# A change to a kernel

A Trainium2 kernel in raw Bass. Each change is traced through the code before it is run; then its result is given, and at the end why.

## The inputs

From the reference program:

~~~python
D_MODEL = 1024
BATCH = 1
SEQ = 512
DEPTH = 1
MEM_TOKENS = 256
D_FF = 2816
NORM_EPS = 1e-6
GDN_HEADS = 4
GDN_HEAD_DIM = 128
GDN_WIDTH = GDN_HEADS * GDN_HEAD_DIM
GDN_CONV = 4
GDN_CHUNK = 64
MOBA_HEADS = 4
MOBA_HEAD_DIM = 64
MOBA_WIDTH = MOBA_HEADS * MOBA_HEAD_DIM
MOBA_BLOCK = 256
MOBA_TOPK = 3
MOBA_Q_BLOCK = 128
MEM_HEADS = 4
MEM_HEAD_DIM = 64
MEM_WIDTH = MEM_HEADS * MEM_HEAD_DIM
D_MIX = GDN_WIDTH + MOBA_WIDTH + MEM_WIDTH
IN_SPLITS = (GDN_WIDTH, GDN_WIDTH, GDN_WIDTH, GDN_WIDTH, GDN_HEADS, GDN_HEADS,
             MOBA_WIDTH, MOBA_WIDTH, MOBA_WIDTH, MEM_WIDTH)
kernel_name = "hymba_gdn_moba_macaron_layer"
_drawn_inputs = setup_inputs
def setup_inputs(seed: int = 0) -> dict:
    key = jax.random.key(seed)
    ks = jax.random.split(key, 24)
    f32 = jnp.float32
    L = DEPTH
    d_in = sum(IN_SPLITS)
    def dense(k, fan_in, fan_out):
        return jax.random.normal(k, (L, fan_in, fan_out), f32) * fan_in ** -0.5
    def gain(k, n):
        return 1.0 + 0.02 * jax.random.normal(k, (L, n), f32)
    dt = jnp.exp(jax.random.uniform(ks[8], (L, GDN_HEADS), f32, math.log(1e-3), math.log(1e-1)))
    return {
        "x": jax.random.normal(ks[0], (BATCH, SEQ, D_MODEL), f32),
        "mem": jax.random.normal(ks[1], (BATCH, MEM_TOKENS, D_MODEL), f32),
        "ffn1_norm": gain(ks[2], D_MODEL),
        "ffn1_w_gate": dense(ks[3], D_MODEL, D_FF),
        "ffn1_w_up": dense(ks[4], D_MODEL, D_FF),
        "ffn1_w_down": dense(ks[5], D_FF, D_MODEL),
        "mix_norm": gain(ks[6], D_MODEL),
        "w_in": dense(ks[7], D_MODEL, d_in),
        "gdn_conv_w": jax.random.normal(ks[9], (L, GDN_CONV, 3 * GDN_WIDTH), f32) * GDN_CONV ** -0.5,
        "gdn_a_log": jnp.log(jax.random.uniform(ks[10], (L, GDN_HEADS), f32, 1.0, 16.0)),
        "gdn_dt_bias": dt + jnp.log(-jnp.expm1(-dt)),
        "gdn_out_norm": gain(ks[11], GDN_HEAD_DIM),
        "moba_q_norm": gain(ks[12], MOBA_HEAD_DIM),
        "moba_k_norm": gain(ks[13], MOBA_HEAD_DIM),
        "mem_norm": gain(ks[14], D_MODEL),
        "w_mem_kv": dense(ks[15], D_MODEL, 2 * MEM_WIDTH),
        "mem_q_norm": gain(ks[16], MEM_HEAD_DIM),
        "mem_k_norm": gain(ks[17], MEM_HEAD_DIM),
        "w_out": dense(ks[18], D_MIX, D_MODEL),
        "ffn2_norm": gain(ks[19], D_MODEL),
        "ffn2_w_gate": dense(ks[20], D_MODEL, D_FF),
        "ffn2_w_up": dense(ks[21], D_MODEL, D_FF),
        "ffn2_w_down": dense(ks[22], D_FF, D_MODEL),
    }
def setup_inputs(seed=0):
    import zlib
    import numpy as np
    out = dict(_drawn_inputs(seed))
    spreads = {}
    factors = {'ffn1_norm': 5.773,
     'mix_norm': 4.022,
     'gdn_out_norm': 20.352,
     'moba_q_norm': 196.241,
     'moba_k_norm': 144.86,
     'mem_norm': 32.981,
     'mem_q_norm': 27.458,
     'mem_k_norm': 33.616,
     'ffn2_norm': 34.517}
    for name, (base, spread) in spreads.items():
        noise = np.random.default_rng([zlib.crc32(name.encode()), seed]).standard_normal(out[name].shape)
        drawn = base * np.exp(spread * noise) if base else spread * noise
        out[name] = __import__('jax').numpy.asarray(drawn.astype(out[name].dtype))
    for name, factor in factors.items():
        out[name] = (out[name] * factor).astype(out[name].dtype)
    return out
~~~

## The kernel

This version passes the check below. Parts that the changes do not touch are left out, as marked.

~~~python
from contextlib import ExitStack
import concourse.bass as bass
from concourse import mybir
F32 = mybir.dt.float32
F32R = mybir.dt.float32r
ALU = mybir.AluOpType
ACT = mybir.ActivationFunctionType
AX = mybir.AxisListType
P = 128
T = 512
NC_ = T // P
D = 1024
KD = D // P
M = 256
MC = M // P
FG = 2816 // 256
H = 4
DH = 64
EPS = 1e-6
SCALE = DH ** -0.5
LEVELS = 7
SLOPES = [2.0 ** (-8.0 * (h + 1) / H) for h in range(H)]
U_MEM = 0
U_FFN = [2, 2 + 3 * FG + 12 + 4]
U_IN = 2 + 3 * FG
U_OUT = U_IN + 12
UNITS = U_FFN[1] + 3 * FG
RAW = 2
RING = 3
C_ID, C_UP, C_ONE, C_NEG, C_LEV = 0, P, 2 * P, 3 * P, 4 * P
C_REL = C_LEV + LEVELS * P
C_SEL = C_REL + T
C_N = C_SEL + 2
S_G1, S_GM, S_G2, S_GMEM = 0, KD, 2 * KD, 3 * KD
S_CONV = 4 * KD
S_OG = S_CONV + 12 * 4
S_MQ, S_MK, S_CQ, S_CK = S_OG + 1, S_OG + 2, S_OG + 3, S_OG + 4
S_ALOG = S_OG + 5
S_DT = S_ALOG + H
S_N = S_DT + H
def build(nc, stream, x_in, mem_in, ab_in, small_in, const_in, out):
    with ExitStack() as ctx:
        arena_bytes = 208 * 1024
        arena = ctx.enter_context(nc.sbuf_tensor("arena", [P, (arena_bytes - 600) // 4], F32))
# ... lines 45 to 54 left out
        def sem(name):
            return ctx.enter_context(nc.semaphore(name))
# ... lines 57 to 59 left out
        raw, _, _ = place("raw", [P, RAW, 2048])
        whi, whi_at, _ = place("whi", [P, RING, 2048], F32R)
        wlo, wlo_at, _ = place("wlo", [P, RING, 2048], F32R)
        rbc, _, _ = place("rbc", [P, T])
        cst, _, _ = place("cst", [P, C_N])
        small, _, _ = place("small", [P, S_N])
        abr, _, _ = place("abr", [P, KD, 8])
        abhi, _, _ = place("abhi", [P, KD, 8], F32R)
        ablo, _, _ = place("ablo", [P, KD, 8], F32R)
        rtm, _, _ = place("rtm", [P, 3, NC_])
        rmem, _, _ = place("rmem", [P, MC])
        msq_, _, _ = place("stat_mean", [P, 48])
# ... lines 72 to 76 left out
        rmk, _, _ = place("rmk", [P, 2, MC, 2])
# ... lines 78 to 90 left out
        ck, _, _ = place("ck", [P, 2, M])
# ... lines 92 to 118 left out
        sqx, _, sqx_end = place("sqx", [P, KD, T], at=z_at)
# ... lines 120 to 122 left out
        memsq, _, nxt2 = place("memsq", [P, KD, M], at=mid)
        mksq, _, _ = place("mksq", [P, 2, M], at=nxt2)
# ... lines 125 to 127 left out
        x_hi, x_lo, x_sq = (ahi, ahi, ahi2), (alo, alo, alo2), (sqx, sqx, sqx2)
# ... lines 129 to 131 left out
        psum = [ctx.enter_context(nc.psum_tensor(f"bank{i}", [P, T], F32)) for i in range(8)]
        ident, upper = cst[:, C_ID:C_ID + P], cst[:, C_UP:C_UP + P]
        ones, negmask = cst[:, C_ONE:C_ONE + P], cst[:, C_NEG:C_NEG + P]
        headsel = cst[:, C_SEL:C_SEL + 2]
        def level(l):
            return cst[:, C_LEV + l * P:C_LEV + (l + 1) * P]
        def over_heads(ap):
            return ap.unsqueeze(1).broadcast_to([P, H, P])
        def heads(bank):
            return psum[bank][:, :].rearrange("p (h t) -> p h t", h=H)
        def col(c):
            return small[:, c:c + 1]
        (G_A, G_B, G_NEG, G_EXP, G_LN, G_G, G_EB, G_BETA, G_GC, G_GL, G_GT, G_EG, G_EGL, G_ET,
         G_RKB, G_SR) = range(16)
        def gate(n, m=1):
            return gates[:, n:n + m, :]
        def gate_hc(n):
            return gates[:, n, :].rearrange("p (h c) -> p h c", h=H)
        def gcol(n, h, c):
            return gates[:, n, h * NC_ + c:h * NC_ + c + 1]
        cst_in, small_sem, ab_sem, out_done = (sem(n) for n in ("cst_in", "small_sem", "ab_sem", "out_done"))
        mem_sems = [sem(f"mem_in{i}") for i in range(2)]
        x_sem = [sem(f"x_in{i}") for i in range(4)]
        raw_in = [sem(f"raw_in{i}") for i in range(RAW)]
        w_hi, w_lo, w_used = sem("w_hi"), sem("w_lo"), sem("w_used")
        dve_chain, act_chain = sem("dve_chain"), sem("act_chain")
        ab_hi, ab_lo = sem("ab_hi"), sem("ab_lo")
        mem_hi, mem_lo, mem_sq, mem_sum, mem_stat = (
            sem(n) for n in ("mem_hi", "mem_lo", "mem_sq", "mem_sum", "mem_stat"))
        ck_ps, cv_ps, rm_ready, rmbc_ps, rmbc_sb = (
            sem(n) for n in ("ck_ps", "cv_ps", "rm_ready", "rmbc_ps", "rmbc_sb"))
        ck_raw, ck_sq, ck_stat, rmk_ready, ckbc_ps, ck_ready = (
            sem(n) for n in ("ck_raw", "ck_sq", "ck_stat", "rmk_ready", "ckbc_ps", "ck_ready"))
        mean_ready, root_ready = sem("mean_ready"), sem("root_ready")
        a_hi, a_lo, sq_ready, stat_done = sem("a_hi"), sem("a_lo"), sem("sq_ready"), sem("stat_done")
        rtm_ready, rbc_ps, r_ready = sem("rtm_ready"), sem("rbc_ps"), sem("r_ready")
        gate_done, gate_scaled, silu_done, up_done = (
            sem(n) for n in ("gate_done", "gate_scaled", "silu_done", "up_done"))
        silu_scaled, h_done, h_hi, h_lo = sem("silu_scaled"), sem("h_done"), sem("h_hi"), sem("h_lo")
# ... lines 171 to 193 left out
        def wslice(parts, u, k, c0, n, width):
            s = u % RING
            return parts[:, s, k * width + c0:k * width + c0 + n]
        LAST = LEVELS - 1
        def n_x(pair, l, j):
            return 2 * (LEVELS * pair + l) + j
        def n_t(pair, l, j):
            return 2 * (LEVELS * pair + l - 1) + j
        def n_y(pair, l, j):
            return 2 * (LAST * pair + l - 1) + j
        PREP_BANKS = [(3, 4, 5, 6), (4, 5, 6, 7)]
        INV_BANKS = [((3, 4), (5, 6)), ((4, 5), (6, 7))]
        def in_bank(q):
            return q % 4 if q < 16 else (q - 16) % 3
        A_PREP, A_LEVEL0, A_LEVEL, A_SCAN = 0, 4, 5, 19
        jobs = [(kind, h, c) for c in range(NC_) for kind in ("moba", "mem") for h in range(H)]
        NJ = len(jobs)
        JC = 2 * H
        block = ctx.enter_context(nc.Block())
        @block.sync
        def _(sp):
            sp.dma_start(small[:], small_in).then_inc(small_sem, 16)
            for i in range(2):
                sp.dma_start(memx[:, 4 * i:4 * i + 4, :], mem_in[:, 4 * i:4 * i + 4, :]).then_inc(mem_sems[i], 16)
            sp.dma_start(raw[:, 0, :], stream[0:1, :, :].rearrange("o p n -> (o p) n")).then_inc(raw_in[0], 16)
            sp.dma_start(cst[:], const_in).then_inc(cst_in, 16)
            sp.dma_start(raw[:, 1, :], stream[1:2, :, :].rearrange("o p n -> (o p) n")).then_inc(raw_in[1], 16)
            for i in range(4):
                sp.dma_start(x[:, 2 * i:2 * i + 2, :], x_in[:, 2 * i:2 * i + 2, :]).then_inc(x_sem[i], 16)
            sp.dma_start(abr[:], ab_in).then_inc(ab_sem, 16)
            with sp.Fori(1, UNITS // RAW) as i:
                for s in range(RAW):
                    sp.wait_ge(w_lo, RAW * i + (s + 1 - RAW))
                    sp.dma_start(raw[:, s, :], stream[bass.ds(i * RAW + s, 1), :, :].rearrange("o p n -> (o p) n")
                                 ).then_inc(raw_in[s], 16)
            for d in range(KD):
                sp.wait_ge(x_added, 2 * KD * FG - KD + d + 1)
                sp.dma_start(out[:, d, :], x[:, d, :]).then_inc(out_done, 16)
            sp.wait_ge(out_done, 16 * KD)
        @block.gpsimd
        def _(pool):
            period = RAW * RING
            MIX = U_IN // period * period + period
            MIX_END = (U_OUT + 2) // period * period + period
            def split(u, count):
                pool.wait_ge(w_hi, count + 1)
                nc.gpsimd.tensor_tensor(wlo[:, u % RING, :], raw[:, u % RAW, :],
                                        whi[:, u % RING, :].bitcast(F32), ALU.subtract).then_inc(w_lo, 1)
            pool.wait_ge(w_lo, 1)
            for s in range(1, period):
                split(s, s)
            with pool.Fori(1, MIX // period) as i:
                for s in range(period):
                    split(s, i * period + s)
            def masks(pair, l):
                for j in range(2):
                    if l == 0:
                        pool.wait_ge(at_ready, 4 * (2 * pair + j + 1))
                        if pair == 1:
                            pool.wait_ge(w_used, U_OUT)
                    elif l == 1:
                        pool.wait_ge(bt_ps, 2 * pair + j + 1)
                    else:
                        pool.wait_ge(y_ps, n_y(pair, l - 1, j) + 1)
                    nc.gpsimd.tensor_tensor(bm[pair][:, j, :, :], at_[:, j, :, :], over_heads(level(l)),
                                            ALU.mult).then_inc(b_ready, 1)
            pool.wait_ge(cst_in, 16)
            for u in range(MIX, U_IN + 12):
                split(u, u)
            for l in range(LEVELS):
# ... lines 264 to 275 left out
        def _(act):
            A = nc.scalar
            def weight_hi(u, count=None, loads=None):
                count = u if count is None else count
                loads = u // RAW if loads is None else loads
                act.wait_ge(raw_in[u % RAW], loads * 16 + 16)
                if not (isinstance(count, int) and count < RING):
                    act.wait_ge(w_used, count + (1 - RING))
                A.activation(whi[:, u % RING, :], raw[:, u % RAW, :], ACT.Copy).then_inc(w_hi, 1)
            def sqrt(n, width):
                act.wait_ge(mean_ready, n + 1)
                A.activation(root[:, 0:width], msq_[:, 0:width], ACT.Sqrt).then_inc(root_ready, 1)
            def x_parts(stage, gain, ready, unit=None):
                for d in range(KD):
                    if d == 3 and unit is not None:
                        weight_hi(unit)
                    ready(d)
                    A.activation(x_hi[stage][:, d, :], x[:, d, :], ACT.Copy, scale=col(gain + d)).then_inc(a_hi, 1)
                    A.activation(x_sq[stage][:, d, :], x[:, d, :], ACT.Square).then_inc(sq_ready, 1)
            act.wait_ge(small_sem, 16)
            for k in range(KD):
                act.wait_ge(mem_sems[k // 4], 16)
                A.activation(memhi[:, k, :], memx[:, k, :], ACT.Copy, scale=col(S_GMEM + k)).then_inc(mem_hi, 1)
            weight_hi(0)
            A.activation(memsq[:, :, :], memx[:, :, :], ACT.Square).then_inc(mem_sq, 1)
            weight_hi(1)
            sqrt(0, MC)
            x_parts(0, S_G1, lambda d: act.wait_ge(x_sem[d // 2], 16))
            weight_hi(2)
            weight_hi(3)
            act.wait_ge(rmbc_ps, 1)
            A.activation(rbc[:, 0:M], psum[2][:, 0:M], ACT.Copy).then_inc(rmbc_sb, 1)
            act.wait_ge(ck_raw, 2)
            A.activation(mksq[:, :, :], ck[:, :, :], ACT.Square).then_inc(ck_sq, 1)
            act.wait_ge(ab_sem, 16)
            A.activation(abhi[:], abr[:], ACT.Copy).then_inc(ab_hi, 1)
            sqrt(1, NC_)
            weight_hi(4)
            sqrt(2, 4 * MC)
            def ffn_last(f, units):
                n0, u0 = 2 * FG * f, U_FFN[f]
                i = FG - 1
                for a in range(2):
                    act.wait_ge(gate_scaled, 2 * i + (n0 + a + 1))
                    A.activation(gbuf[:, a, :], gbuf[:, a, :], ACT.Silu).then_inc(silu_done, 1)
                act.wait_ge(w_used, 3 * i + (u0 - 1))
                for a in range(2):
                    act.wait_ge(h_done, 2 * i + (n0 + a + 1))
                    A.activation(hhi[:, a, :], gbuf[:, a, :], ACT.Copy).then_inc(h_hi, 1)
                for u in units:
                    weight_hi(u)
            def ffn_pair(f, j):
                n0, u0 = 2 * FG * f, U_FFN[f]
                for b in range(2):
# ... lines 330 to 332 left out
                    def hi(m):
                        v = u0 + 3 * b + m
                        weight_hi(v, 6 * j + v, 3 * j + v // RAW)
                    act.wait_ge(w_used, 6 * j + (u0 + 3 * b - 1))
                    for a in range(2):
                        act.wait_ge(h_done, 4 * j + (n0 + 2 * b + a + 1))
                        A.activation(hhi[:, 2 * b + a, :], gbuf[:, a, :], ACT.Copy).then_inc(h_hi, 1)
                    hi(3)
                    hi(4)
# ... lines 342 to 344 left out
            ffn_last(0, (U_IN, U_IN + 1))
            x_parts(1, S_GM, lambda d: act.wait_ge(x_added, KD * (FG - 1) + d + 1))
            for n in range(9):
                weight_hi(U_IN + n + 2)
# ... lines 349 to 378 left out
            def prep_decay(c):
                g = PREP_BANKS[c // 2][0]
                act.wait_ge(dpre, c + 1)
                A.activation(dec[:], dec[:], ACT.Exp).then_inc(dexp, 1)
                A.activation(heads(g), heads(g), ACT.Exp).then_inc(eg_ready, 1)
# ... lines 384 to 392 left out
            def level_copy(pair, l, j):
                t, y = INV_BANKS[pair][j]
                act.wait_ge(xt_ps, n_t(pair, l, j) + 1)
                A.activation(xt[:, 2 * pair + j, :, :], heads(t), ACT.Copy).then_inc(xt_sb, 1)
                if l <= LAST:
                    act.wait_ge(y_ps, n_y(pair, l, j) + 1)
                    A.activation(ysb[pair][:, j, :, :], heads(y), ACT.Copy).then_inc(y_sb, 1)
# ... lines 400 to 477 left out
            for h in range(H):
                act.wait_ge(y_tm, h + 1)
                if h == 0:
                    act.wait_ge(exp_done, NJ)
                A.activation(ahi[:, h, :], qkv[:, 8 + h, :], ACT.Copy).then_inc(y_hi, 1)
            weight_hi(U_OUT + 3)
            weight_hi(U_OUT + 4)
            x_parts(2, S_G2, lambda d: act.wait_ge(xo_added, d + 1), U_OUT + 5)
            weight_hi(U_FFN[1] + 2)
            sqrt(7, NC_)
# ... lines 488 to 491 left out
        def _(dve):
            V = nc.vector
            links = [0]
            def link(ins):
                links[0] += 1
                ins.then_inc(dve_chain, 1)
                dve.wait_ge(dve_chain, links[0])
            def mean(n, src, dst, scale):
                V.tensor_scalar(dst, src, scale, EPS, ALU.mult, ALU.add).then_inc(mean_ready, 1)
                dve.wait_ge(mean_ready, n + 1)
            def rsqrt(n, width, dst, done):
                m, y, t, i0 = msq_[:, 0:width], root[:, 0:width], newt[:, 0:width], inv0[:, 0:width]
                dve.wait_ge(root_ready, n + 1)
                link(V.reciprocal(i0, y))
                link(V.scalar_tensor_tensor(out=t, in0=m, scalar=-0.5, in1=i0, op0=ALU.mult, op1=ALU.mult))
                link(V.tensor_tensor(t, t, i0, ALU.mult))
                V.scalar_tensor_tensor(out=dst, in0=t, scalar=1.5, in1=i0, op0=ALU.add,
                                       op1=ALU.mult).then_inc(done, 1)
            def x_low(stage, gain, d):
                dve.wait_ge(a_hi, KD * stage + d + 1)
                V.scalar_tensor_tensor(out=x_lo[stage][:, d, :], in0=x[:, d, :], scalar=col(gain + d),
                                       in1=x_hi[stage][:, d, :].bitcast(F32), op0=ALU.mult,
                                       op1=ALU.subtract).then_inc(a_lo, 1)
            def sum_tiles(sq, done):
                link(V.tensor_tensor(sq[:, 0:4, :], sq[:, 0:4, :], sq[:, 4:8, :], ALU.add))
                link(V.tensor_tensor(sq[:, 0:2, :], sq[:, 0:2, :], sq[:, 2:4, :], ALU.add))
                V.tensor_tensor(sq[:, 0, :], sq[:, 0, :], sq[:, 1, :], ALU.add).then_inc(done, 1)
            def x_stat(stage, n):
                dve.wait_ge(sq_ready, KD * (stage + 1))
                sum_tiles(x_sq[stage], sum_ready)
                dve.wait_ge(stat_done, stage + 1)
                mean(n, psum[4][:, 0:NC_], msq_[:, 0:NC_], 1.0 / D)
                rsqrt(n, NC_, rtm[:, stage, :], rtm_ready)
                dve.wait_ge(rbc_ps, stage + 1)
                V.tensor_copy(rbc[:], psum[5][:]).then_inc(r_ready, 1)
                dve.wait_ge(r_ready, stage + 1)
            dve.wait_ge(small_sem, 16)
            V.tensor_tensor(gain_qk[:, 0:1], col(S_MQ), col(S_MK), ALU.mult).then_inc(dve_chain, 1)
            V.tensor_tensor(gain_qk[:, 1:2], col(S_CQ), col(S_CK), ALU.mult).then_inc(dve_chain, 1)
            links[0] += 2
            dve.wait_ge(dve_chain, links[0])
            for k in range(KD):
                dve.wait_ge(mem_hi, k + 1)
                V.scalar_tensor_tensor(out=memlo[:, k, :], in0=memx[:, k, :], scalar=col(S_GMEM + k),
                                       in1=memhi[:, k, :].bitcast(F32), op0=ALU.mult,
                                       op1=ALU.subtract).then_inc(mem_lo, 1)
            dve.wait_ge(w_hi, 1)
            V.tensor_tensor(wlo[:, 0, :], raw[:, 0, :], whi[:, 0, :].bitcast(F32), ALU.subtract).then_inc(w_lo, 1)
            dve.wait_ge(mem_sq, 1)
            sum_tiles(memsq, mem_sum)
            dve.wait_ge(mem_stat, 1)
            mean(0, psum[3][:, 0:MC], msq_[:, 0:MC], 1.0 / D)
            rsqrt(0, MC, rmem[:, :], rm_ready)
            dve.wait_ge(rm_ready, 1)
            for d in range(KD):
                x_low(0, S_G1, d)
            for c in range(MC):
                dve.wait_ge(cv_ps, c + 1)
                V.tensor_scalar(cv[:, c, :], psum[6 + c][:, 0:M], rmem[:, c:c + 1], None,
                                ALU.mult).then_inc(dve_chain, 1)
                links[0] += 1
            dve.wait_ge(ck_ps, 2)
            dve.wait_ge(rmbc_sb, 1)
            for j in range(2):
                V.tensor_tensor(ck[:, j, :], psum[4 + j][:, 0:M], rbc[:, 0:M], ALU.mult).then_inc(ck_raw, 1)
            dve.wait_ge(ab_hi, 1)
            V.tensor_tensor(ablo[:], abr[:], abhi[:].bitcast(F32), ALU.subtract).then_inc(ab_lo, 1)
            def ck_finish():
                dve.wait_ge(ckbc_ps, 1)
                dve.wait_ge(ck_raw, 2)
                V.scalar_tensor_tensor(out=ck[:].rearrange("p j t -> p (j t)"), in0=psum[7][:],
                                       scalar=gain_qk[:, 1:2], in1=ck[:].rearrange("p j t -> p (j t)"),
                                       op0=ALU.mult, op1=ALU.mult).then_inc(ck_ready, 1)
            def ffn_hidden(n_of):
                for a in range(2):
                    dve.wait_ge(gate_done, n_of(a) + 1)
                    if not (isinstance(n_of(a), int) and n_of(a) < 2):
                        dve.wait_ge(h_hi, n_of(a) + (-1))
                        dve.wait_ge(h_lo, n_of(a) + (-1))
                    V.tensor_tensor(gbuf[:, a, :], psum[a][:], rbc[:], ALU.mult).then_inc(gate_scaled, 1)
                for a in range(2):
                    dve.wait_ge(silu_done, n_of(a) + 1)
                    V.tensor_tensor(gbuf[:, a, :], gbuf[:, a, :], rbc[:], ALU.mult).then_inc(silu_scaled, 1)
                for a in range(2):
                    dve.wait_ge(up_done, n_of(a) + 1)
                    dve.wait_ge(silu_scaled, n_of(a) + 1)
                    V.tensor_tensor(gbuf[:, a, :], psum[2 + a][:], gbuf[:, a, :], ALU.mult).then_inc(h_done, 1)
            def ffn_low(n_of, b):
                for a in range(2):
                    dve.wait_ge(h_hi, n_of(a) + 1)
                    V.tensor_tensor(hlo[:, 2 * b + a, :], gbuf[:, a, :], hhi[:, 2 * b + a, :].bitcast(F32),
                                    ALU.subtract).then_inc(h_lo, 1)
            def ffn_add(before, d):
                dve.wait_ge(down_done, before + (d + 1))
                V.scalar_tensor_tensor(out=x[:, d, :], in0=psum[4 + d % 4][:], scalar=0.5, in1=x[:, d, :],
                                       op0=ALU.mult, op1=ALU.add).then_inc(x_added, 1)
            def ffn(f):
                n0, d0 = 2 * FG * f, KD * FG * f
                ffn_hidden(lambda a: n0 + a)
                ffn_low(lambda a: n0 + a, 0)
                if f == 0:
                    ck_finish()
                with dve.Fori(0, FG // 2) as j:
                    for b in range(2):
                        n_of = lambda a, b=b: 4 * j + (n0 + 2 * (b + 1) + a)
                        ffn_hidden(n_of)
                        ffn_low(n_of, 1 - b)
                        dve.wait_ge(gate_scaled, 4 * j + (n0 + 2 * b + 4))
                        for d in range(KD):
                            ffn_add(2 * KD * j + (d0 + KD * b), d)
                dve.wait_ge(x_added, d0 + KD * (FG - 1))
            x_stat(0, 1)
            dve.wait_ge(ck_stat, 1)
            mean(2, psum[6][:, 0:4 * MC], msq_[:, 0:4 * MC], 1.0 / DH)
            rsqrt(2, 4 * MC, rmk[:].rearrange("p j c e -> p (j c e)"), rmk_ready)
            ffn(0)
            for d in range(KD):
# ... lines 609 to 611 left out
            x_low(1, S_GM, KD - 1)
            V.memset(cin[:, :, 0:3], 0.0).then_inc(dve_chain, 1)
            links[0] += 1
            x_stat(1, 3)
            dve.wait_ge(dve_chain, links[0])
            def evacuate(q, dst):
                dve.wait_ge(p_done, q + 1)
                V.tensor_tensor(dst, psum[in_bank(q)][:], rbc[:], ALU.mult).then_inc(p_evac, 1)
            def conv(q):
                o, i = cout[:, q % 2, :], cin[:, q % 2, :]
# ... lines 622 to 682 left out
            def mv_evacuate(c):
                dve.wait_ge(p_done, 18 + c + 1)
                V.tensor_scalar(mv[:, c, :], psum[in_bank(18 + c)][:, 0:M], rtm[:, 1, c:c + 1], None,
                                ALU.mult).then_inc(p_evac, 1)
# ... lines 687 to 715 left out
            def level_zero(pair):
                for j in range(2):
                    dve.wait_ge(bt_ps, 2 * pair + j + 1)
                    V.tensor_tensor(xn[pair][:, j, :, :], over_heads(ident), heads(INV_BANKS[pair][j][1]),
                                    ALU.subtract).then_inc(x_upd, 1)
            def level_update(pair, l):
                for j in range(2):
                    x_j = xn[pair][:, j, :, :]
                    dve.wait_ge(xyx_ps, n_y(pair, l, j) + 1)
                    dve.wait_ge(x_upd, n_x(pair, l - 1, j) + 1)
                    V.tensor_tensor(x_j, x_j, heads(INV_BANKS[pair][j][1]), ALU.subtract).then_inc(x_upd, 1)
# ... lines 727 to 828 left out
            for h in range(H):
# ... lines 830 to 834 left out
                if h >= 1:
                    dve.wait_ge(y_hi, h)
                    V.tensor_tensor(alo[:, h - 1, :], qkv[:, 7 + h, :], ahi[:, h - 1, :].bitcast(F32),
                                    ALU.subtract).then_inc(y_lo, 1)
            dve.wait_ge(y_hi, H)
            V.tensor_tensor(alo[:, H - 1, :], qkv[:, 11, :], ahi[:, H - 1, :].bitcast(F32),
                            ALU.subtract).then_inc(y_lo, 1)
            for d in range(KD):
                dve.wait_ge(wo_ps, d + 1)
# ... lines 844 to 852 left out
        def _(pe):
            E = nc.tensor
            def split_product(dst, w, act_, n, last, flip=False, used=0):
                terms = ((w[0], act_[0]), (w[0], act_[1]), (w[1], act_[0]))
                if flip:
                    terms = tuple((b, a) for a, b in terms)
                for i, (a, b) in enumerate(terms):
                    ins = E.matmul(dst, a, b, start=(n == 0 and i == 0), stop=(n == last and i == 2))
                    if used and i == 0:
                        ins.then_inc(w_used, int(used))
                return ins
            def wparts(u, k, c0, n, width):
                return wslice(whi, u, k, c0, n, width), wslice(wlo, u, k, c0, n, width)
            def x_stats(stage):
                pe.wait_ge(sum_ready, stage + 1)
                for c in range(NC_):
                    i = E.matmul(psum[4][:, c:c + 1], x_sq[stage][:, 0, c * P:(c + 1) * P], ones[:, 0:1],
                                 start=True, stop=True)
                    if c == 0:
                        i.then_inc(w_used, 1)
                i.then_inc(stat_done, 1)
            def spread(bank, c0, column):
                return E.matmul(psum[bank][:, c0:c0 + P], column, ident, start=True, stop=True)
            def spread_pair(bank, c0, two, used=False):
                for e in range(2):
                    i = E.matmul(psum[bank][e * DH:(e + 1) * DH, c0:c0 + P], two[:, e:e + 1].broadcast_to([P, DH]),
                                 ident, start=True, stop=True)
                    if used and e == 0:
                        i.then_inc(w_used, 1)
                return i
            def x_spread(stage):
                pe.wait_ge(rtm_ready, stage + 1)
                for c in range(NC_):
                    i = spread(5, c * P, rtm[:, stage, c:c + 1].broadcast_to([P, P]))
                i.then_inc(rbc_ps, 1)
            pe.wait_ge(w_lo, 1)
            for j in range(2):
                for k in range(KD):
                    if j == 0:
                        pe.wait_ge(mem_lo, k + 1)
                    i = split_product(psum[4 + j][:, 0:M], wparts(0, k, j * P, P, 256),
                                      (memhi[:, k, :], memlo[:, k, :]), k, KD - 1)
                i.then_inc(ck_ps, 1)
            pe.wait_ge(cst_in, 16)
            pe.wait_ge(mem_sum, 1)
            for c in range(MC):
                i = E.matmul(psum[3][:, c:c + 1], memsq[:, 0, c * P:(c + 1) * P], ones[:, 0:1],
                             start=True, stop=True)
                if c == 0:
                    i.then_inc(w_used, 1)
            i.then_inc(mem_stat, 1)
            pe.wait_ge(w_lo, 2)
            for c in range(MC):
                for k in range(KD):
                    i = split_product(psum[6 + c][:, 0:M], wparts(1, k, 0, M, 256),
                                      (memhi[:, k, c * P:(c + 1) * P], memlo[:, k, c * P:(c + 1) * P]),
                                      k, KD - 1, flip=True)
                i.then_inc(cv_ps, 1)
            pe.wait_ge(rm_ready, 1)
            for c in range(MC):
                i = spread(2, c * P, rmem[:, c:c + 1].broadcast_to([P, P]))
                if c == 0:
                    i.then_inc(w_used, 1)
            i.then_inc(rmbc_ps, 1)
            def ck_stats():
                pe.wait_ge(ck_sq, 1)
                for j in range(2):
                    for c in range(MC):
                        n = 2 * (j * MC + c)
                        i = E.matmul(psum[6][:, n:n + 2], mksq[:, j, c * P:(c + 1) * P], headsel,
                                     start=True, stop=True)
                i.then_inc(ck_stat, 1)
            def ck_spread():
                pe.wait_ge(rmk_ready, 1)
                for j in range(2):
                    for c in range(MC):
                        i = spread_pair(7, j * M + c * P, rmk[:, j, c, :])
                i.then_inc(ckbc_ps, 1)
            def up_tile(u, a, bank, done, free=None, used=False, stage=0):
                if free is not None:
                    pe.wait_ge(*free)
                for k in range(KD):
                    i = split_product(psum[bank][:], wparts(u, k, a * P, P, 256),
                                      (x_hi[stage][:, k, :], x_lo[stage][:, k, :]), k, KD - 1, used=used and k == 0)
                return i.then_inc(done, 1)
# ... lines 938 to 946 left out
            def ffn(f, stage):
                n0, u0, d0 = 2 * FG * f, U_FFN[f], KD * FG * f
                pe.wait_ge(w_lo, u0 + 1)
                for k in range(KD):
                    pe.wait_ge(a_lo, KD * stage + k + 1)
                    i = split_product(psum[0][:], wparts(u0, k, 0, P, 256),
                                      (x_hi[stage][:, k, :], x_lo[stage][:, k, :]), k, KD - 1,
                                      used=f == 1 and k == 0)
                i.then_inc(gate_done, 1)
                up_tile(u0, 1, 1, gate_done, stage=stage)
                if f == 0:
                    pe.wait_ge(ck_raw, 2)
                x_stats(stage)
                pe.wait_ge(w_lo, u0 + 2)
                if f == 0:
                    pe.wait_ge(rmbc_sb, 1)
                up_tile(u0 + 1, 0, 2, up_done, stage=stage)
                if f == 0:
                    ck_stats()
                x_spread(stage)
                up_tile(u0 + 1, 1, 3, up_done, stage=stage)
                if f == 0:
                    ck_spread()
                with pe.Fori(0, FG // 2) as j:
                    for b in range(2):
                        v = u0 + 2 + 3 * b
                        pe.wait_ge(w_lo, 6 * j + (v + 1))
                        for a in range(2):
                            up_tile(v, a, a, gate_done, (gate_scaled, 4 * j + (n0 + 2 * b + a + 1)), a == 0, stage)
                        pe.wait_ge(w_lo, 6 * j + (v + 2))
                        for a in range(2):
                            up_tile(v + 1, a, 2 + a, up_done, (h_done, 4 * j + (n0 + 2 * b + a + 1)), a == 0,
                                    stage)
                        pe.wait_ge(w_lo, 6 * j + (v + 3))
                        pe.wait_ge(h_lo, 4 * j + (n0 + 2 * b + 2))
                        pe.wait_ge(gate_scaled, 4 * j + (n0 + 2 * b + 4))
                        down(v + 2, b, 2 * KD * j + (d0 + KD * b))
                pe.wait_ge(w_lo, u0 + 3 * FG)
                pe.wait_ge(h_lo, n0 + 2 * FG)
                pe.wait_ge(x_added, d0 + KD * (FG - 1))
                down(u0 + 3 * FG - 1, 0, d0 + KD * (FG - 1))
            ffn(0, 0)
            def in_tile(q, n, a):
                if q >= 4:
                    pe.wait_ge(p_evac, q - 3 if q < 19 else q - 2)
                up_tile(U_IN + n, a, in_bank(q), p_done, used=n >= 2 and a == 0)
            def mv_tile(c):
                q = 18 + c
                pe.wait_ge(p_evac, q - 3 if q < 19 else q - 2)
                for k in range(KD):
                    i = split_product(psum[in_bank(q)][:, 0:M], wparts(U_IN + 9, k, 0, M, 256),
# ... lines 998 to 1098 left out
            def level_turn(pair, l, j):
                pe.wait_ge(x_upd, n_x(pair, l - 1, j) + 1)
                if l >= 2:
                    pe.wait_ge(xt_sb, n_t(pair, l - 1, j) + 1)
                for h in range(H):
                    i = E.transpose(heads(INV_BANKS[pair][j][0])[:, h, :], xn[pair][:, j, h, :], ident)
                i.then_inc(xt_ps, 1)
# ... lines 1106 to 1257 left out
            def out_terms(d, ks, used=0):
                for k in ks:
                    terms = split_product(psum[4 + d % 4][:], wparts(U_OUT + d // 2, k, (d % 2) * P, P, 256),
                                          (ahi[:, k, :], alo[:, k, :]), order.index(k), KD - 1,
                                          used=used if k == order[0] else 0)
                return terms
# ... lines 1264 to 1300 left out
def columns(w, start, n):
    return w[:, start:start + n].reshape(KD, P, n).transpose(1, 0, 2).reshape(P, KD * n)
def kernel(**inputs):
# ... lines 1304 to 1307 left out
    def ffn_units(g, u, d):
        def down(i):
            return d[256 * i:256 * (i + 1)].reshape(2, P, D).transpose(1, 0, 2).reshape(P, 2 * D)
        units = [columns(g, 0, 256), columns(u, 0, 256)]
        for i in range(1, FG):
            units += [columns(g, 256 * i, 256), columns(u, 256 * i, 256), down(i - 1)]
        return units + [down(FG - 1)]
# ... lines 1315 to 1321 left out
    def per_partition(v):
        return v.reshape(-1, P).T
# ... lines 1324 to 1338 left out
    args = [nc.dram_tensor(k, v.shape, F32, kind="ExternalInput").ap() for k, v in arrays.items()]
    args.append(nc.dram_tensor("out", (P, KD, T), F32, kind="ExternalOutput").ap())
# ... lines 1341 to 1344 left out
~~~

## The check

Each version is built for the chip and then run in the instruction-level simulator with its race detector on. The run must end, and the outputs must be finite and agree with the reference within bounds. A version can fail by a data race, a semaphore race, a deadlock, NaN or inf, wrong values, a read of memory that it has not written, or a refusal by the build. The simulator fills memory that was never written with NaN and refuses most reads of bytes that still belong to an earlier tile.

## Change 1, to the kernel above

~~~diff
--- before.py
+++ after.py
@@ -27,6 +27,7 @@
 UNITS = U_FFN[1] + 3 * FG
 RAW = 2
 RING = 3
+EARLY = 3
 C_ID, C_UP, C_ONE, C_NEG, C_LEV = 0, P, 2 * P, 3 * P, 4 * P
 C_REL = C_LEV + LEVELS * P
 C_SEL = C_REL + T
@@ -149,11 +150,14 @@
             return gates[:, n, :].rearrange("p (h c) -> p h c", h=H)
         def gcol(n, h, c):
             return gates[:, n, h * NC_ + c:h * NC_ + c + 1]
-        cst_in, small_sem, ab_sem, out_done = (sem(n) for n in ("cst_in", "small_sem", "ab_sem", "out_done"))
+        cst_in, masks_in, small_sem, ab_sem, out_done = (
+            sem(n) for n in ("cst_in", "masks_in", "small_sem", "ab_sem", "out_done"))
         mem_sems = [sem(f"mem_in{i}") for i in range(2)]
         x_sem = [sem(f"x_in{i}") for i in range(4)]
         raw_in = [sem(f"raw_in{i}") for i in range(RAW)]
         w_hi, w_lo, w_used = sem("w_hi"), sem("w_lo"), sem("w_used")
+        cv_ready = sem("cv_ready")
+        half_in, half_hi, half_lo = sem("half_in"), sem("half_hi"), sem("half_lo")
         dve_chain, act_chain = sem("dve_chain"), sem("act_chain")
         ab_hi, ab_lo = sem("ab_hi"), sem("ab_lo")
         mem_hi, mem_lo, mem_sq, mem_sum, mem_stat = (
@@ -164,6 +168,7 @@
             sem(n) for n in ("ck_raw", "ck_sq", "ck_stat", "rmk_ready", "ckbc_ps", "ck_ready"))
         mean_ready, root_ready = sem("mean_ready"), sem("root_ready")
         a_hi, a_lo, sq_ready, stat_done = sem("a_hi"), sem("a_lo"), sem("sq_ready"), sem("stat_done")
+        sq_pool = sem("sq_pool")
         rtm_ready, rbc_ps, r_ready = sem("rtm_ready"), sem("rbc_ps"), sem("r_ready")
         gate_done, gate_scaled, silu_done, up_done = (
             sem(n) for n in ("gate_done", "gate_scaled", "silu_done", "up_done"))
@@ -201,6 +206,7 @@
             return 2 * (LEVELS * pair + l - 1) + j
         def n_y(pair, l, j):
             return 2 * (LAST * pair + l - 1) + j
+        STAT_BANKS = [(6, 7), (4, 5), (4, 5)]
         PREP_BANKS = [(3, 4, 5, 6), (4, 5, 6, 7)]
         INV_BANKS = [((3, 4), (5, 6)), ((4, 5), (6, 7))]
         def in_bank(q):
@@ -215,13 +221,21 @@
             sp.dma_start(small[:], small_in).then_inc(small_sem, 16)
             for i in range(2):
                 sp.dma_start(memx[:, 4 * i:4 * i + 4, :], mem_in[:, 4 * i:4 * i + 4, :]).then_inc(mem_sems[i], 16)
-            sp.dma_start(raw[:, 0, :], stream[0:1, :, :].rearrange("o p n -> (o p) n")).then_inc(raw_in[0], 16)
-            sp.dma_start(cst[:], const_in).then_inc(cst_in, 16)
+            sp.dma_start(raw[:, 0, 0:1024], stream[0:1, :, 0:1024].rearrange("o p n -> (o p) n")).then_inc(half_in, 16)
+            sp.dma_start(raw[:, 0, 1024:], stream[0:1, :, 1024:].rearrange("o p n -> (o p) n")).then_inc(raw_in[0], 16)
             sp.dma_start(raw[:, 1, :], stream[1:2, :, :].rearrange("o p n -> (o p) n")).then_inc(raw_in[1], 16)
             for i in range(4):
+                if i == 3:
+                    sp.wait_ge(w_lo, 1)
+                    sp.dma_start(raw[:, 0, :], stream[2:3, :, :].rearrange("o p n -> (o p) n")).then_inc(raw_in[0], 16)
                 sp.dma_start(x[:, 2 * i:2 * i + 2, :], x_in[:, 2 * i:2 * i + 2, :]).then_inc(x_sem[i], 16)
+            sp.dma_start(cst[:, 0:C_LEV], const_in[:, 0:C_LEV]).then_inc(cst_in, 16)
+            sp.dma_start(cst[:, C_SEL:C_N], const_in[:, C_SEL:C_N]).then_inc(cst_in, 16)
+            sp.wait_ge(w_lo, 2)
+            sp.dma_start(raw[:, 1, :], stream[3:4, :, :].rearrange("o p n -> (o p) n")).then_inc(raw_in[1], 16)
             sp.dma_start(abr[:], ab_in).then_inc(ab_sem, 16)
-            with sp.Fori(1, UNITS // RAW) as i:
+            sp.dma_start(cst[:, C_LEV:C_SEL], const_in[:, C_LEV:C_SEL]).then_inc(masks_in, 16)
+            with sp.Fori(2, UNITS // RAW) as i:
                 for s in range(RAW):
                     sp.wait_ge(w_lo, RAW * i + (s + 1 - RAW))
                     sp.dma_start(raw[:, s, :], stream[bass.ds(i * RAW + s, 1), :, :].rearrange("o p n -> (o p) n")
@@ -239,8 +253,11 @@
                 pool.wait_ge(w_hi, count + 1)
                 nc.gpsimd.tensor_tensor(wlo[:, u % RING, :], raw[:, u % RAW, :],
                                         whi[:, u % RING, :].bitcast(F32), ALU.subtract).then_inc(w_lo, 1)
-            pool.wait_ge(w_lo, 1)
-            for s in range(1, period):
+            for d in range(4, KD):
+                pool.wait_ge(x_sem[d // 2], 16)
+                nc.gpsimd.tensor_tensor(sqx[:, d, :], x[:, d, :], x[:, d, :], ALU.mult).then_inc(sq_pool, 1)
+            pool.wait_ge(w_lo, EARLY)
+            for s in range(EARLY, period):
                 split(s, s)
             with pool.Fori(1, MIX // period) as i:
                 for s in range(period):
@@ -257,7 +274,7 @@
                         pool.wait_ge(y_ps, n_y(pair, l - 1, j) + 1)
                     nc.gpsimd.tensor_tensor(bm[pair][:, j, :, :], at_[:, j, :, :], over_heads(level(l)),
                                             ALU.mult).then_inc(b_ready, 1)
-            pool.wait_ge(cst_in, 16)
+            pool.wait_ge(masks_in, 16)
             for u in range(MIX, U_IN + 12):
                 split(u, u)
             for l in range(LEVELS):
@@ -290,26 +307,38 @@
                     if d == 3 and unit is not None:
                         weight_hi(unit)
                     ready(d)
-                    A.activation(x_hi[stage][:, d, :], x[:, d, :], ACT.Copy, scale=col(gain + d)).then_inc(a_hi, 1)
-                    A.activation(x_sq[stage][:, d, :], x[:, d, :], ACT.Square).then_inc(sq_ready, 1)
+                    x_high(stage, gain, d)
+                    x_square(stage, d)
             act.wait_ge(small_sem, 16)
             for k in range(KD):
                 act.wait_ge(mem_sems[k // 4], 16)
                 A.activation(memhi[:, k, :], memx[:, k, :], ACT.Copy, scale=col(S_GMEM + k)).then_inc(mem_hi, 1)
-            weight_hi(0)
+            act.wait_ge(half_in, 16)
+            A.activation(whi[:, 0, 0:1024], raw[:, 0, 0:1024], ACT.Copy).then_inc(half_hi, 1)
+            act.wait_ge(raw_in[0], 16)
+            A.activation(whi[:, 0, 1024:], raw[:, 0, 1024:], ACT.Copy).then_inc(w_hi, 1)
+            weight_hi(1)
+            def x_high(stage, gain, d):
+                A.activation(x_hi[stage][:, d, :], x[:, d, :], ACT.Copy, scale=col(gain + d)).then_inc(a_hi, 1)
+            def x_square(stage, d):
+                A.activation(x_sq[stage][:, d, :], x[:, d, :], ACT.Square).then_inc(sq_ready, 1)
+            for d in range(KD):
+                act.wait_ge(x_sem[d // 2], 16)
+                x_high(0, S_G1, d)
+                if d == 5:
+                    weight_hi(2)
             A.activation(memsq[:, :, :], memx[:, :, :], ACT.Square).then_inc(mem_sq, 1)
-            weight_hi(1)
+            weight_hi(3)
+            for d in range(4):
+                x_square(0, d)
             sqrt(0, MC)
-            x_parts(0, S_G1, lambda d: act.wait_ge(x_sem[d // 2], 16))
-            weight_hi(2)
-            weight_hi(3)
             act.wait_ge(rmbc_ps, 1)
-            A.activation(rbc[:, 0:M], psum[2][:, 0:M], ACT.Copy).then_inc(rmbc_sb, 1)
+            A.activation(rbc[:, 0:M], psum[3][:, 0:M], ACT.Copy).then_inc(rmbc_sb, 1)
+            sqrt(1, NC_)
             act.wait_ge(ck_raw, 2)
             A.activation(mksq[:, :, :], ck[:, :, :], ACT.Square).then_inc(ck_sq, 1)
             act.wait_ge(ab_sem, 16)
             A.activation(abhi[:], abr[:], ACT.Copy).then_inc(ab_hi, 1)
-            sqrt(1, NC_)
             weight_hi(4)
             sqrt(2, 4 * MC)
             def ffn_last(f, units):
@@ -517,13 +546,22 @@
                 link(V.tensor_tensor(sq[:, 0:2, :], sq[:, 0:2, :], sq[:, 2:4, :], ALU.add))
                 V.tensor_tensor(sq[:, 0, :], sq[:, 0, :], sq[:, 1, :], ALU.add).then_inc(done, 1)
             def x_stat(stage, n):
-                dve.wait_ge(sq_ready, KD * (stage + 1))
+                dve.wait_ge(sq_ready, KD * stage + (KD if stage else 4))
+                if stage == 0:
+                    dve.wait_ge(sq_pool, 4)
                 sum_tiles(x_sq[stage], sum_ready)
                 dve.wait_ge(stat_done, stage + 1)
-                mean(n, psum[4][:, 0:NC_], msq_[:, 0:NC_], 1.0 / D)
+                mean(n, psum[STAT_BANKS[stage][0]][:, 0:NC_], msq_[:, 0:NC_], 1.0 / D)
                 rsqrt(n, NC_, rtm[:, stage, :], rtm_ready)
+                if stage == 0:
+                    dve.wait_ge(rmbc_sb, 1)
+                    for j in range(2):
+                        V.tensor_tensor(ck[:, j, :], psum[4 + j][:, 0:M], rbc[:, 0:M], ALU.mult).then_inc(ck_raw, 1)
+                    dve.wait_ge(ab_hi, 1)
+                    V.tensor_tensor(ablo[:], abr[:], abhi[:].bitcast(F32), ALU.subtract).then_inc(ab_lo, 1)
+                    dve.wait_ge(ck_raw, 2)
                 dve.wait_ge(rbc_ps, stage + 1)
-                V.tensor_copy(rbc[:], psum[5][:]).then_inc(r_ready, 1)
+                V.tensor_copy(rbc[:], psum[STAT_BANKS[stage][1]][:]).then_inc(r_ready, 1)
                 dve.wait_ge(r_ready, stage + 1)
             dve.wait_ge(small_sem, 16)
             V.tensor_tensor(gain_qk[:, 0:1], col(S_MQ), col(S_MK), ALU.mult).then_inc(dve_chain, 1)
@@ -535,31 +573,35 @@
                 V.scalar_tensor_tensor(out=memlo[:, k, :], in0=memx[:, k, :], scalar=col(S_GMEM + k),
                                        in1=memhi[:, k, :].bitcast(F32), op0=ALU.mult,
                                        op1=ALU.subtract).then_inc(mem_lo, 1)
+            dve.wait_ge(half_hi, 1)
+            V.tensor_tensor(wlo[:, 0, 0:1024], raw[:, 0, 0:1024], whi[:, 0, 0:1024].bitcast(F32),
+                            ALU.subtract).then_inc(half_lo, 1)
             dve.wait_ge(w_hi, 1)
-            V.tensor_tensor(wlo[:, 0, :], raw[:, 0, :], whi[:, 0, :].bitcast(F32), ALU.subtract).then_inc(w_lo, 1)
+            V.tensor_tensor(wlo[:, 0, 1024:], raw[:, 0, 1024:], whi[:, 0, 1024:].bitcast(F32),
+                            ALU.subtract).then_inc(w_lo, 1)
+            def weight_lo(u):
+                dve.wait_ge(w_hi, u + 1)
+                V.tensor_tensor(wlo[:, u % RING, :], raw[:, u % RAW, :], whi[:, u % RING, :].bitcast(F32),
+                                ALU.subtract).then_inc(w_lo, 1)
+            weight_lo(1)
+            for d in range(KD):
+                x_low(0, S_G1, d)
+                if d == 5:
+                    weight_lo(2)
             dve.wait_ge(mem_sq, 1)
             sum_tiles(memsq, mem_sum)
             dve.wait_ge(mem_stat, 1)
-            mean(0, psum[3][:, 0:MC], msq_[:, 0:MC], 1.0 / D)
+            mean(0, psum[2][:, 0:MC], msq_[:, 0:MC], 1.0 / D)
             rsqrt(0, MC, rmem[:, :], rm_ready)
             dve.wait_ge(rm_ready, 1)
-            for d in range(KD):
-                x_low(0, S_G1, d)
             for c in range(MC):
                 dve.wait_ge(cv_ps, c + 1)
                 V.tensor_scalar(cv[:, c, :], psum[6 + c][:, 0:M], rmem[:, c:c + 1], None,
-                                ALU.mult).then_inc(dve_chain, 1)
-                links[0] += 1
-            dve.wait_ge(ck_ps, 2)
-            dve.wait_ge(rmbc_sb, 1)
-            for j in range(2):
-                V.tensor_tensor(ck[:, j, :], psum[4 + j][:, 0:M], rbc[:, 0:M], ALU.mult).then_inc(ck_raw, 1)
-            dve.wait_ge(ab_hi, 1)
-            V.tensor_tensor(ablo[:], abr[:], abhi[:].bitcast(F32), ALU.subtract).then_inc(ab_lo, 1)
+                                ALU.mult).then_inc(cv_ready, 1)
             def ck_finish():
                 dve.wait_ge(ckbc_ps, 1)
                 dve.wait_ge(ck_raw, 2)
-                V.scalar_tensor_tensor(out=ck[:].rearrange("p j t -> p (j t)"), in0=psum[7][:],
+                V.scalar_tensor_tensor(out=ck[:].rearrange("p j t -> p (j t)"), in0=psum[5][:],
                                        scalar=gain_qk[:, 1:2], in1=ck[:].rearrange("p j t -> p (j t)"),
                                        op0=ALU.mult, op1=ALU.mult).then_inc(ck_ready, 1)
             def ffn_hidden(n_of):
@@ -602,7 +644,7 @@
                 dve.wait_ge(x_added, d0 + KD * (FG - 1))
             x_stat(0, 1)
             dve.wait_ge(ck_stat, 1)
-            mean(2, psum[6][:, 0:4 * MC], msq_[:, 0:4 * MC], 1.0 / DH)
+            mean(2, psum[4][:, 0:4 * MC], msq_[:, 0:4 * MC], 1.0 / DH)
             rsqrt(2, 4 * MC, rmk[:].rearrange("p j c e -> p (j c e)"), rmk_ready)
             ffn(0)
             for d in range(KD):
@@ -866,7 +908,7 @@
             def x_stats(stage):
                 pe.wait_ge(sum_ready, stage + 1)
                 for c in range(NC_):
-                    i = E.matmul(psum[4][:, c:c + 1], x_sq[stage][:, 0, c * P:(c + 1) * P], ones[:, 0:1],
+                    i = E.matmul(psum[STAT_BANKS[stage][0]][:, c:c + 1], x_sq[stage][:, 0, c * P:(c + 1) * P], ones[:, 0:1],
                                  start=True, stop=True)
                     if c == 0:
                         i.then_inc(w_used, 1)
@@ -883,50 +925,50 @@
             def x_spread(stage):
                 pe.wait_ge(rtm_ready, stage + 1)
                 for c in range(NC_):
-                    i = spread(5, c * P, rtm[:, stage, c:c + 1].broadcast_to([P, P]))
+                    i = spread(STAT_BANKS[stage][1], c * P, rtm[:, stage, c:c + 1].broadcast_to([P, P]))
                 i.then_inc(rbc_ps, 1)
-            pe.wait_ge(w_lo, 1)
+            pe.wait_ge(half_lo, 1)
             for j in range(2):
                 for k in range(KD):
                     if j == 0:
                         pe.wait_ge(mem_lo, k + 1)
+                        if k == KD // 2:
+                            pe.wait_ge(w_lo, 1)
                     i = split_product(psum[4 + j][:, 0:M], wparts(0, k, j * P, P, 256),
                                       (memhi[:, k, :], memlo[:, k, :]), k, KD - 1)
                 i.then_inc(ck_ps, 1)
-            pe.wait_ge(cst_in, 16)
-            pe.wait_ge(mem_sum, 1)
-            for c in range(MC):
-                i = E.matmul(psum[3][:, c:c + 1], memsq[:, 0, c * P:(c + 1) * P], ones[:, 0:1],
-                             start=True, stop=True)
-                if c == 0:
-                    i.then_inc(w_used, 1)
-            i.then_inc(mem_stat, 1)
             pe.wait_ge(w_lo, 2)
             for c in range(MC):
                 for k in range(KD):
                     i = split_product(psum[6 + c][:, 0:M], wparts(1, k, 0, M, 256),
                                       (memhi[:, k, c * P:(c + 1) * P], memlo[:, k, c * P:(c + 1) * P]),
-                                      k, KD - 1, flip=True)
+                                      k, KD - 1, flip=True, used=c == 0 and k == 0)
                 i.then_inc(cv_ps, 1)
-            pe.wait_ge(rm_ready, 1)
-            for c in range(MC):
-                i = spread(2, c * P, rmem[:, c:c + 1].broadcast_to([P, P]))
-                if c == 0:
-                    i.then_inc(w_used, 1)
-            i.then_inc(rmbc_ps, 1)
+            def mem_stats():
+                pe.wait_ge(cst_in, 32)
+                pe.wait_ge(mem_sum, 1)
+                for c in range(MC):
+                    i = E.matmul(psum[2][:, c:c + 1], memsq[:, 0, c * P:(c + 1) * P], ones[:, 0:1],
+                                 start=True, stop=True)
+                i.then_inc(mem_stat, 1)
+            def mem_spread():
+                pe.wait_ge(rm_ready, 1)
+                for c in range(MC):
+                    i = spread(3, c * P, rmem[:, c:c + 1].broadcast_to([P, P]))
+                i.then_inc(rmbc_ps, 1)
             def ck_stats():
                 pe.wait_ge(ck_sq, 1)
                 for j in range(2):
                     for c in range(MC):
                         n = 2 * (j * MC + c)
-                        i = E.matmul(psum[6][:, n:n + 2], mksq[:, j, c * P:(c + 1) * P], headsel,
+                        i = E.matmul(psum[4][:, n:n + 2], mksq[:, j, c * P:(c + 1) * P], headsel,
                                      start=True, stop=True)
                 i.then_inc(ck_stat, 1)
             def ck_spread():
                 pe.wait_ge(rmk_ready, 1)
                 for j in range(2):
                     for c in range(MC):
-                        i = spread_pair(7, j * M + c * P, rmk[:, j, c, :])
+                        i = spread_pair(5, j * M + c * P, rmk[:, j, c, :])
                 i.then_inc(ckbc_ps, 1)
             def up_tile(u, a, bank, done, free=None, used=False, stage=0):
                 if free is not None:
@@ -951,19 +993,22 @@
                     pe.wait_ge(a_lo, KD * stage + k + 1)
                     i = split_product(psum[0][:], wparts(u0, k, 0, P, 256),
                                       (x_hi[stage][:, k, :], x_lo[stage][:, k, :]), k, KD - 1,
-                                      used=f == 1 and k == 0)
+                                      used=k == 0)
                 i.then_inc(gate_done, 1)
+                if f == 0:
+                    mem_stats()
                 up_tile(u0, 1, 1, gate_done, stage=stage)
                 if f == 0:
-                    pe.wait_ge(ck_raw, 2)
+                    mem_spread()
+                    pe.wait_ge(mean_ready, 1)
+                    pe.wait_ge(cv_ready, MC)
+                pe.wait_ge(w_lo, u0 + 2)
                 x_stats(stage)
-                pe.wait_ge(w_lo, u0 + 2)
+                up_tile(u0 + 1, 0, 2, up_done, stage=stage)
+                x_spread(stage)
                 if f == 0:
                     pe.wait_ge(rmbc_sb, 1)
-                up_tile(u0 + 1, 0, 2, up_done, stage=stage)
-                if f == 0:
                     ck_stats()
-                x_spread(stage)
                 up_tile(u0 + 1, 1, 3, up_done, stage=stage)
                 if f == 0:
                     ck_spread()
~~~

### Trace

Step 1. The diff in order.
- `EARLY = 3`; new semaphores `masks_in`, `cv_ready`, `half_in`, `half_hi`, `half_lo`, `sq_pool`; `STAT_BANKS = [(6, 7), (4, 5), (4, 5)]`.
- Sync queue: unit 0 in halves, units 2 and 3 loaded early, `cst` in three pieces, Fori from 2.
- Pool: squares `sqx` d=4..7, then splits from unit 3; `masks_in` replaces `cst_in`.
- ACT: unit 0 in halves, all `x_high(0)` before `memsq`, only four `x_square(0, d)`, rbc from bank 3, `sqrt(1)` earlier.
- DVE: `x_stat` counts and banks, ck scaling moved into stage 0, units 0 to 2 split here, `mean(0)` from bank 2, ck statistics in banks 4 and 5.
- PE: memory statistics and spread moved into `ffn(0)`, `w_used` increments moved, waits reordered.

Step 2. Stream loads. `raw_in[0]` reaches 16 with the second half of unit 0 and 32 with unit 2; `weight_hi(2)` asks for 1*16+16 = 32. Unit 2 is issued after `w_lo` 1, which follows `raw_in[0]` 16, so the two increments cannot be mixed. Unit 3 follows `w_lo` 2, and `weight_hi(3)` asks for 32 on `raw_in[1]`. Fori at i=2, s=0 waits for 4+0+1-2 = 3: unit 2 split, slot 0 free. At s=1 it waits for 4. The counts agree.

Step 3. Is unit 0 consumed by halves correctly? PE starts at `half_lo` 1 and reads columns k*256+c0; for k=3, j=1 the last column is 1023. At k=4 it waits for `w_lo` 1. No column is read before its half is split.

Step 4. Can DVE and Pool increments of `w_lo` meet the same wait? DVE gives 1, 2, 3; Pool begins with `pool.wait_ge(w_lo, EARLY)`, so its first increment is the fourth. `split(3, 3)` waits for `w_hi` 4. Ordered.

Step 5. `w_used`. The increments are now the first cv matmul (unit 0 finished), the first gate matmul (unit 1), and `x_stats(0)` (unit 2), three as before. The skill's TensorE page states that matmuls complete in program order, so each means that the previous unit's reads are over. `weight_hi(3)` needs 1 and `weight_hi(4)` needs 2. For f=1, `used=k == 0` is what the old condition gave.

Step 6. Does the start-up cycle close? ACT reaches `weight_hi(2)` after x_high(5); its load needs `w_lo` 1, which DVE gives after `mem_lo` and `w_hi` 1. `x_sem[3]` follows that load. DVE's x_low and `weight_lo(2)` follow ACT's `a_hi` and `w_hi`. `memsq` comes next on ACT, then `weight_hi(3)` on `w_used` 1 from cv. PE's gate tile needs `w_lo` 3 and `a_lo`; `mem_stats` needs `cst_in` 32 from two DMAs and `mem_sum`. `sqrt(0)` then gets `mean_ready` 1, and `rm_ready` releases `mem_spread`. Nothing stalls to this point.

Step 7. PSUM in `ffn(0)`. Bank 2 is written by `mem_stats`, read by `mean(0)`, and rewritten by `up_tile(u0 + 1, 0, 2, ...)` after `mean_ready` 1. Bank 3 is written by `mem_spread`, read by ACT, and rewritten after `rmbc_sb` 1. Banks 6 and 7 are read by the cv scaling and rewritten after `cv_ready` 2. Bank 4 is rewritten by `ck_stats` after `ck_sq`, which follows `ck_raw` 2; bank 5 by `ck_spread` after `rmk_ready`, still later. No pair is left open in these lines.

Step 8. The removed `ck_ps` wait: DVE reads banks 4 and 5 after `rmbc_sb` 1, which follows `rmbc_ps`, a later matmul than the ck products. Closed by PE's completion order. `rbc` is overwritten after `ck_raw` 2, so its readers are done.

Step 9. Stage 0 of `x_stat`: `sq_ready` is asked for KD*0 + 4 = 4 and `sq_pool` for 4. ACT gives `for d in range(4): x_square(0, d)`, that is 4; Pool gives 4 for d=4..7. The sums read complete data. Does `sqx` overlap `memx` or `memsq`? The placement lines are left out, so that is not judged.

Step 10. Stage 1 of `x_stat`. The line is `dve.wait_ge(sq_ready, KD * stage + (KD if stage else 4))`, with stage=1: 8 + 8 = 16. What has incremented `sq_ready` by then? Stage 0 gave 4, not 8, since the other four squares increment `sq_pool`. `x_parts(1, S_GM, ...)` calls `x_square(1, d)` for eight d, giving 12. The next printed increments are in `x_parts(2, ...)`. So 12 meets a demand of 16.

Step 11. Could another increment fill the gap? The earlier version waited for KD*(stage+1) = 16 with exactly 8 + 8 supplied by printed lines, and the diff adds no other `sq_ready` increment. An unseen early increment would have made that count loose, and nothing printed suggests one. Could `x_parts(2)` run first? Each of its steps needs `xo_added`, made after the output projection, and the projections need `evacuate` on DVE, which stands behind `x_stat(1, 3)`. DVE executes its waits in program order, so it cannot get there.

Step 12. What follows: `sum_ready` never reaches 2, so PE's `x_stats(1)` would never pass, and `sqrt(3, ...)` never gets its mean. The input projection's `p_evac` stops as well. Stage 2 would have the same shortfall, 20 against 24, but is not reached.

Step 13. Masks. `cst[:, C_LEV:C_SEL]` is waited for only by Pool, before splitting unit 36 and later. Readers of the relative-position columns lie in left-out lines; the in-projection's `w_lo` waits can carry the order to them. No fault is shown.

Step 14. Weighing. The start of the kernel and the first FFN trace clean in the printed lines, except for unseen placement. The first certain fault on every schedule is the wait for `sq_ready` 16 when only 12 can arrive: DVE should stop at `x_stat(1, 3)` and the other engines behind it. The forecast is a deadlock.

Verdict before the run: it deadlocks (chance of passing: 4 in 100).

### Result

The version deadlocked.

~~~text
DeadlockException: Deadlock detected!
simulate(): machine quiescent with 62 timeline(s) still parked — deadlock:
  core 0 I-1513: parked on SemWait { wait: SyncWait { sync_type: semaphore, id: 144, ant_name: Some("sq_ready"), wait_mode: sem_ge_imm, wait_value: Some(16), wait_reg: None }, receive_overhead_ns: 7 }
  core 0 I-239: parked on SemWait { wait: SyncWait { sync_type: semaphore, id: 113, ant_name: Some("w_hi"), wait_mode: sem_ge_imm, wait_value: Some(39), wait_reg: None }, receive_overhead_ns: 35 }
[cut]
~~~

## Trying a fix

Step 10 found it: the DVE wait of `x_stat(1, 3)` is the message's `sq_ready` 16, against 12 increments. The stage-independent offset must be 4, so the demands become 4, 12 and 20. The same expression serves stage 2, so one line mends both.

~~~diff
--- before.py
+++ after.py
@@ -547,5 +547,5 @@
                 V.tensor_tensor(sq[:, 0, :], sq[:, 0, :], sq[:, 1, :], ALU.add).then_inc(done, 1)
             def x_stat(stage, n):
-                dve.wait_ge(sq_ready, KD * stage + (KD if stage else 4))
+                dve.wait_ge(sq_ready, KD * stage + 4)
                 if stage == 0:
                     dve.wait_ge(sq_pool, 4)
~~~

ACT supplies 4, then 8, then 8 increments, so 12 and 20 are reached exactly when all squares of stages 1 and 2 are written, and neither wait is loose. The patch adds no access. The remaining risk is what the deadlock hid: left-out readers of the constants now covered by `masks_in`, and left-out waits on `cst_in` or `dve_chain`. The printed counts after this point agree, so a pass is likely. Chance of passing: 88 in 100.

The patched version passed the check.

The pass confirms that the demands of 12 and 20 on `sq_ready` are met, and that the check finds no race or deadlock behind the first one; the patched version was not run on a chip. The patch cures the fault and gives up no part of the change: each wait still covers all of ACT's squares up to its stage. The forecast's worry about left-out readers and waits was a guess, and no fault showed there.

## Why change 1 failed

The rule comes from the code: a `wait_ge` passes only when increments reach its value, and where each increment is 1 and the next stage's increments stand behind the wait, a cumulative wait that is to cover all the stages up to its own must ask for exactly what they supply. Before the change every stage gave eight increments of `sq_ready`, so `KD * (stage + 1)` matched at each stage. A chip would hang too (not run): the Trainium skill's page on debugging hangs lists an unsatisfiable set of semaphore waits among the causes of a hang.

The trace in hindsight. The forecast of a deadlock was right. Steps 10 and 11 decided it, and they hold. Recounts agree: `w_lo` 3 for Fori's first wait, `raw_in` 32 for units 2 and 3, and three early `w_used` increments. Step 9 left the overlap of `sqx` with `memx` and `memsq` open, and step 13 left the readers of the relative-position columns open, both on left-out lines. The patched version keeps those lines, so its pass shows that the check finds no fault there. The stage-2 shortfall of step 12 is absent from the patched version, where the wait is for 20.

To carry over. When part of a semaphore's increments moves to another engine and another semaphore, recount every later cumulative wait on the old one, since a shortfall in the first stage carries into all the stages after it.
